# A change to a kernel

A Trainium2 kernel in raw Bass. Each change is traced through the code before it is run; then its result is given, and at the end why.

## The inputs

From the reference program:

~~~python
D_MODEL = 1024
BATCH = 1
SEQ = 128
DEPTH = 2
DEC_BATCH = 1
DEC_SEQ = 512
PAST_LEN = 128
GRID_W = 64
A_HEADS = 8
A_QK_DIM = 64
A_V_DIM = 128
A_WIDTH = A_HEADS * A_V_DIM
ROPE_BASE = 10000.0
Q_BLOCK = 128
POOL_WINDOWS = (2, 4, 8, 16)
POOL_GROUP = 128
POOL_WIDTH = len(POOL_WINDOWS) * POOL_GROUP
CONV_WIDTH = 512
CONV_K = 31
N_BRANCH = 3
N_EXPERTS = 16
EXPERT_FF = 1024
CAPACITY_FACTOR = 2
Q_COLS = A_HEADS * 2 * A_QK_DIM
K_COLS = A_HEADS * 2 * A_QK_DIM
V_COLS = A_WIDTH
CONV_IN = 2 * CONV_WIDTH
IN_WIDTH = Q_COLS + K_COLS + V_COLS + POOL_WIDTH + CONV_IN
SPLIT_POINTS = (Q_COLS, Q_COLS + K_COLS, Q_COLS + K_COLS + V_COLS, Q_COLS + K_COLS + V_COLS + POOL_WIDTH)
EPS = 1e-6
kernel_name = "hybrid_diffattn_pool_conformer_ec_moe_diffusion_step"
~~~

The reference program's inputs, by name, type and shape:

~~~text
x_prompt: float32 [1, 128, 1024]
x_sample: float32 [1, 512, 1024]
c: float32 [1, 1024]
cache_k: float32 [1, 2, 128, 8, 2, 64]
cache_v: float32 [1, 2, 128, 8, 128]
c_ctx: float32 [1024]
rms1_g: float32 [2, 1024]
rms2_g: float32 [2, 1024]
w_ada: float32 [2, 1024, 6144]
b_ada: float32 [2, 6144]
w_in: float32 [2, 1024, 4608]
q_norm_g: float32 [2, 64]
k_norm_g: float32 [2, 64]
lam_vec: float32 [2, 4, 64]
subln_g: float32 [2, 128]
w_proj_a: float32 [2, 1024, 1024]
pool_w: float32 [2, 4, 128, 128]
pool_scale: float32 [2, 512]
w_proj_b: float32 [2, 512, 1024]
conv_w: float32 [2, 31, 512]
conv_b: float32 [2, 512]
conv_ln_g: float32 [2, 512]
conv_ln_b: float32 [2, 512]
w_proj_c: float32 [2, 512, 1024]
w_gate: float32 [2, 1024, 3072]
b_gate: float32 [2, 3072]
w_out: float32 [2, 1024, 1024]
w_router: float32 [2, 1024, 16]
w1: float32 [2, 16, 1024, 1024]
w3: float32 [2, 16, 1024, 1024]
w2: float32 [2, 16, 1024, 1024]
~~~

## The kernel

This version passes the check below. Parts that the changes do not touch are left out, as marked.

~~~python
from contextlib import ExitStack, contextmanager
import numpy as np
import concourse.bass as bass
from concourse import mybir
F32 = mybir.dt.float32
F32R = mybir.dt.float32r
ACT = mybir.ActivationFunctionType
ALU = mybir.AluOpType
AX = mybir.AxisListType
P = 128
D = 1024
KT = D // P
LAT, CTX = 512, 128
TOK = LAT + CTX
HALF = TOK // 2
TT = TOK // P
# ... lines 17 to 19 left out
CW = 256
EXPERTS, FF = 16, 1024
CAP_LAT, CAP_CTX = 2 * LAT // EXPERTS, 2 * CTX // EXPERTS
# ... lines 23 to 25 left out
GROUPS = 4
TAPS, CPAD = 31, 15
CLEN = CPAD + LAT + CPAD + CTX + CPAD
CRUN = LAT + CPAD + CTX
PPAD = 8
PLEN = PPAD + LAT + PPAD + CTX + PPAD
PRUN = LAT + PPAD + CTX
Q0, K0, V0, POOL0, CONVA0, CONVB0 = 0, 1024, 2048, 3072, 3584, 4096
EW = 512
EK = 4
RING = 4
CHUNKS = [(0, 0, 0, 0), (0, 4, 0, 0), (1, 0, 0, 1), (1, 4, 0, 1), (0, 0, 1, 2), (0, 4, 1, 2), (1, 0, 1, 3), (1, 4, 1, 3),
# ... lines 38 to 43 stand in the diff
for _name, _n in (("rms1", 8), ("rms2", 8), ("b_ada", 48), ("pool_scale", 4), ("conv_b", 4), ("ln_g", 4),
                  ("ln_b", 4), ("b_gate", 24), ("subln", 1), ("conv_w", 4 * TAPS), ("router", 8 * 16),
                  ("lam_vec", 256), ("lam_init", 1), ("one_minus", 1),
                  ("pool_w", 512)):
# ... lines 48 to 51 left out
class Seen:
    def __init__(self, eng, name, settled):
        self.eng, self.name, self.n, self.base, self.settled = eng, name, {}, {}, settled
    def settle(self):
        self.eng.sem_inc(self.settled, 1)
# ... lines 57 to 60 left out
    def loop(self, what, count):
# ... lines 62 to 64 left out
        self.settle()
# ... lines 66 to 77 left out
def build(nc, x_prompt, x_sample, cvecs, cache_k, cache_v, small, gains_in, w_ada, w_in, w_proj_a, w_proj_b,
# ... lines 79 to 81 left out
    with ctx:
# ... lines 83 to 92 left out
        mm_ = sb("m", [P, KT, TOK], r_m)
        xtok = sb("xtok", [P, TT, D], r_m)
        sg = sb("conv_gate", [P, GROUPS, TOK], r_m)
# ... lines 96 to 120 left out
        ck = sb("cache_k_tok", [P, CW], r_ring + 94208 + 2560)
        raw = sb("raw", [P, 2, KT, CW], r_raw)
        affw = sb("affw", [EXPERTS, TOK], r_raw)
        cum = sb("cum", [EXPERTS, TOK], r_raw + 2560)
        mask = sb("mask", [EXPERTS, TOK], r_raw + 5120)
        zc = sb("zc", [P, GROUPS + 1, CLEN], r_t2)
        brp = sb("pool_branch", [P, GROUPS, TOK], r_t2 + 13728)
        up = sb("up", [P, GROUPS, PLEN], r_t2 + 23968)
        pt1 = sb("pool_t1", [P, PLEN], r_t2 + 34592)
        pt2 = sb("pool_t2", [P, PLEN], r_t2 + 37248)
        qk_t = sb("qk_t", [P, 2, TOK + TOK + CTX], r_t2 + 23968)
# ... lines 132 to 137 left out
        ident = sb("ident", [P, P], region(512))
# ... lines 139 to 144 left out
        pos = sb("pos", [P, TT, EXPERTS + 1], region(352))
        aff = sb("aff", [P, TT, EXPERTS], region(320))
        st = sb("stats", [P, 64], region(256))
        sel = sb("column_of_ones", [P, 2 * HEADS], region(64))
        top8 = sb("top8", [EXPERTS, 8], region(32))
        r_v = region(6656)
        vb = sb("v_pair", [P, TT + 1, CW], r_v)
# ... lines 152 to 156 left out
        ps = ctx.enter_context(nc.psum_tensor("ps", [P, 8, 512], F32))
        flat = ps[:].rearrange("p b n -> p (b n)")
        ada_ps = ps[:, 7, 0:96].rearrange("p (m c) -> p m c", c=2)
        def small_at(name):
            a, b = SMALL[name]
            return sm[:, a:b]
# ... lines 163 to 169 stand in the diff
        xs_high xs_out ye_hi ye_lo scat scat_out layer_done m_ready ada_out out_ps out_sb y_out attn_free d_done
        dve act pool settled""".split()
        s = {n: ctx.enter_context(nc.semaphore("s_" + n)) for n in names}
        assert len(set(names)) == len(names)
# ... lines 174 to 177 left out
        def _(sp):
            seen = Seen(sp, "sp", s["settled"])
            sp.dma_start(ident[:], ident_in).then_inc(s["const_in"], 16)
# ... lines 181 to 184 left out
            sp.sem_inc(s["raw_free0"], 1)
            sp.sem_inc(s["raw_free1"], 1)
            def chunk(slot, *parts):
                sp.wait_ge(s[f"raw_free{slot}"], seen(f"raw_free{slot}"))
                for dst, src in parts:
                    sp.dma_start(dst, src).then_inc(s[f"raw_full{slot}"], 16)
# ... lines 191 to 201 left out
            with seen.loop("layer", DEPTH) as l:
# ... lines 203 to 218 left out
                with seen.loop("merge", 2) as m:
                    for i, (q, b) in enumerate(MERGE):
# ... lines 221 to 223 left out
                        else:
                            src = (pb_v, pc_v)[b - 1][l, 2 * m + q]
# ... lines 226 to 253 left out
        def _(pool):
# ... lines 255 to 263 left out
            pool.sem_inc(s["small_free"], 1)
            pool.sem_inc(s["attn_free"], 1)
            pool.sem_inc(s["newk_free"], 1)
            pool.sem_inc(s["newv_free"], 1)
            def link(ins):
                ins.then_inc(s["pool"], 1)
                pool.wait_ge(s["pool"], seen("pool"))
            with seen.loop("layer", DEPTH) as l:
# ... lines 272 to 275 left out
                seen.settle()
                pool.dma_start(inv[:], inv_in.partition_broadcast(P)).then_inc(s["pool_in"], 16)
                for a in (0, CPAD + LAT, CLEN - CPAD):
                    nc.gpsimd.memset(zc[:, 1:, a:a + CPAD], 0.0)
                for n, a in enumerate((0, PPAD + LAT, PLEN - PPAD)):
                    ins = nc.gpsimd.memset(up[:, :, a:a + PPAD], 0.0)
# ... lines 282 to 284 left out
                pool.wait_ge(s["up_ready"], seen("up_ready", 2))
                for g in range(GROUPS):
                    src, dst = up[:, g], pt1
                    link(nc.gpsimd.tensor_tensor(dst[:, 1:PLEN], src[:, 0:PLEN - 1], src[:, 1:PLEN], ALU.add))
                    lo, hi = 1, PLEN
                    cur, nxt = pt1, pt2
                    for j in range(g):
                        w = 1 << j
                        lo, hi = lo + w, hi - w
                        link(nc.gpsimd.tensor_tensor(nxt[:, lo:hi], cur[:, lo - w:hi - w], cur[:, lo + w:hi + w], ALU.add))
                        cur, nxt = nxt, cur
                    link(nc.gpsimd.tensor_tensor(nxt[:, PPAD:PPAD + PRUN], cur[:, PPAD:PPAD + PRUN], inv[:, g], ALU.mult))
# ... lines 297 to 303 stand in the diff
                pool.dma_start(rope_s[:], sin_in).then_inc(s["table_in"], 16)
                pool.dma_start(gains[:], gains_in[l]).then_inc(s["table_in"], 16)
                with seen.loop("pair", PAIRS) as g:
                    pool.wait_ge(s["attn_free"], seen("attn_free"))
                    seen.settle()
                    pool.dma_start(ck[:], ck_v[l, g]).then_inc(s["cache_in"], 16)
                    seen.settle()
                    pool.dma_start(vb[:, 4, :], cv_v[l, g]).then_inc(s["cache_in"], 16)
                    for u in range(2):
                        pool.wait_ge(s["qkt2"], seen("qkt2"))
                        nc.gpsimd.tensor_tensor(qk_a[:], qk_a[:], qk_b[:], ALU.add).then_inc(s["roped"], 1)
                        pool.wait_ge(s["roped"], seen("roped"))
                        seen.settle()
                        pool.dma_start(nk_v[l, 2 * g + u], qk_a[:, 4 * CW + P:5 * CW]).then_inc(s["newk_out"], 16)
                        pool.wait_ge(s["newk_out"], seen("newk_out", 16))
                        pool.sem_inc(s["newk_free"], 1)
                    pool.wait_ge(s["v_ready"], seen("v_ready", 2))
                    seen.settle()
                    pool.dma_start(nv_v[l, g], vb[:, 5, :]).then_inc(s["newv_out"], 16)
                    pool.wait_ge(s["newv_out"], seen("newv_out", 16))
                    pool.sem_inc(s["newv_free"], 1)
        def qkT_evac(act, seen, u):
            act.wait_ge(s["qkT"], seen("qkT"))
# ... lines 327 to 332 stand in the diff
                if m == 0:
                    act.wait_ge(s["aT"], seen("aT"))
                src = ps[:, 3 * m:3 * m + 2, 0:HALF] if t < 4 else ps[:, 3 * m, 0:CTX]
                dst = probs[:, m].rearrange("p (a n) -> p a n", a=2) if t < 4 else probs[:, m, 0:CTX]
                nc.scalar.activation(dst, src, ACT.Exp, scale=SCALE, bias=st[:, 36 + m:37 + m],
                                     accum_out=st[:, 40 + m:41 + m]).then_inc(s["expd"], 1)
            act.wait_ge(s["aT"], seen("aT", 0) + 1)
            act.wait_ge(s["av"], seen("av"))
            if t < 4:
                nc.scalar.copy(at_[:].rearrange("p a n -> p (a n)"), flat[:, 6 * 512:6 * 512 + TOK]).then_inc(s["aT_out"], 1)
            else:
                nc.scalar.copy(at_[:, 0], ps[:, 6, 0:P]).then_inc(s["aT_out"], 1)
        @block.scalar
        def _(act):
            seen = Seen(act, "act", s["settled"])
            def link(ins):
                ins.then_inc(s["act"], 1)
                act.wait_ge(s["act"], seen("act"))
            def split_high(slot, rslot):
                act.wait_ge(s[f"raw_full{rslot}"], seen(f"raw_full{rslot}", 32))
                act.wait_ge(s[f"split_free{slot}"], seen(f"split_free{slot}"))
                nc.scalar.copy(w_hi[:, slot], raw[:, rslot]).then_inc(s["hi_done"], 1)
            def skip_raw(rslot, n=1):
                seen(f"raw_full{rslot}", 32 * n)
# ... lines 357 to 365 stand in the diff
                    ada_out(2, ada_row, 8)
                act.wait_ge(s["mods_ready"], seen("mods_ready"))
                for k in range(KT):
                    act.wait_ge(s["tnorm"], seen("tnorm"))
                    for c, (a, b) in ((1, (0, LAT)), (0, (LAT, TOK))):
                        ins = nc.scalar.activation(mm_[:, k, a:b], mm_[:, k, a:b], ACT.Identity,
                                                   scale=coef[:, k, c:c + 1], bias=mods[:, shift + k, c:c + 1])
                    ins.then_inc(s["hnorm"], 1)
            act.wait_ge(s["const_in"], 64)
            nc.scalar.activation(cs[:], cs[:], ACT.Silu).then_inc(s["cs_ready"], 1)
            for k in range(KT):
                act.wait_ge(s["tr_in"], seen("tr_in"))
                b = 2 * (k % 2)
                nc.scalar.copy(x[:, k], flat[:, b * 512:b * 512 + TOK]).then_inc(s["tr_out"], 1)
            act.wait_ge(s["tr_out"], seen("tr_out", KT))
            with seen.loop("layer", DEPTH) as l:
# ... lines 382 to 384 left out
                for k in range(KT):
                    act.wait_ge(s["hnorm"], seen("hnorm"))
                    ins = nc.scalar.copy(h_hi[:, k], mm_[:, k])
# ... lines 388 to 391 left out
                split_high(0, 0)
                split_high(1, 1)
                act.wait_ge(s["hready"], seen("hready"))
                for n in range(3):
                    for u in range(2):
# ... lines 397 to 410 stand in the diff
                for g in range(GROUPS):
                    act.wait_ge(s["poolmm"], seen("poolmm"))
                    b = 2 * (g % 2)
                    nc.scalar.mul(brp[:, g], flat[:, b * 512:b * 512 + TOK],
                                  small_at("pool_scale")[:, g:g + 1]).then_inc(s["pool_br"], 1)
                split_high(0, 0)
                with seen.loop("pair", PAIRS) as g:
                    split_high(1, 0)
                    skip_raw(1, 2)
                    seen("ada", 3)
                    for u in range(2):
                        act.wait_ge(s["proj"], seen("proj"))
                        act.wait_ge(s["newk_free"], seen("newk_free"))
                        nc.scalar.activation(qk_a[:], flat[:, 1536 * u:1536 * u + 1280], ACT.Square).then_inc(s["qksq"], 1)
                        act.wait_ge(s["qkss"], seen("qkss"))
                        nc.scalar.activation(st[:, 8:28], st[:, 8:28], ACT.Sqrt).then_inc(s["qksqrt"], 1)
                        if u == 0:
                            split_high(0, 0)
                            skip_raw(1)
                            qkT_evac(act, seen, 0)
                    act.wait_ge(s["proj"], seen("proj"))
# ... lines 432 to 441 stand in the diff
                            exp_unit(act, seen, t)
                        act.wait_ge(s["av"], seen("av", 0) + 1)
                        nc.scalar.copy(ot[:, 2 * g + u, 0:LAT], ps[:, 2, :])
                        nc.scalar.copy(ot[:, 2 * g + u, LAT:TOK], ps[:, 5, 0:CTX]).then_inc(s["o_out"], 1)
                act.wait_ge(s["o_out"], seen("o_out", 2 * PAIRS))
                act.wait_ge(s["newk_free"], seen("newk_free", 0) + 1)
                act.wait_ge(s["newv_free"], seen("newv_free", 0) + 1)
                for h in range(HEADS):
                    nc.scalar.activation(mm_[:, h], ot[:, h], ACT.Square).then_inc(s["o_sq"], 1)
# ... lines 451 to 453 left out
                for j in range(GROUPS):
                    nc.scalar.activation(mm_[:, j, 0:LAT], zc[:, j, 0:LAT], ACT.Square)
                    nc.scalar.activation(mm_[:, j, LAT:TOK], zc[:, j, LAT + CPAD:CRUN], ACT.Square).then_inc(s["ln_sq"], 1)
# ... lines 457 to 459 left out
                for j in range(GROUPS):
                    for a, b, z in ((0, LAT, 0), (LAT, TOK, CPAD)):
                        ins = nc.scalar.activation(brc[:, j, a:b], zc[:, j, a + z:b + z], ACT.Silu,
                                                   scale=small_at("ln_g")[:, j:j + 1], bias=small_at("ln_b")[:, j:j + 1])
                    ins.then_inc(s["branch_c"], 1)
                seen("branch_c", GROUPS)
                with seen.loop("merge", 2) as m:
                    for i, (q, b) in enumerate(MERGE):
                        split_high((i + 1) % 2, 0)
# ... lines 469 to 471 left out
                        for j in range(2):
                            for h in range(2):
                                ins = nc.scalar.activation(sigd[:, 2 * j + h], ps[:, 2 * j + h, 0:HALF], ACT.Sigmoid,
                                                           bias=sm[:, bass.ds(4 * m + (SMALL["b_gate"][0] + 8 * b + 2 * q + j), 1)])
                        ins.then_inc(s["sig"], 1)
                        act.wait_ge(s["sig"], seen("sig"))
                        act.sem_inc(s["set_free0"], 1)
                        seen("proj")
# ... lines 480 to 489 stand in the diff
                nc.scalar.activation(aff[:], aff[:], ACT.Exp).then_inc(s["rt_b"], 1)
                for t in range(TT):
                    act.wait_ge(s["h2tok_ps"], seen("h2tok_ps"))
                    b = 2 * (t % 2)
                    nc.scalar.copy(t_hi[:, t], flat[:, b * 512:b * 512 + D]).then_inc(s["h2tok_hi"], 1)
                def high(n, done):
# ... lines 496 to 499 left out
                    nc.scalar.copy(m_hi[:, r], m_raw[:, r]).then_inc(s["m_high"], 1)
                def silu(c):
                    nc.scalar.activation(hid[:], ps[0:SLOTS, 2 * c, :], ACT.Silu).then_inc(s["silu"], 1)
                def turned_high(c):
                    act.wait_ge(s["hid_t"], seen("hid_t"))
                    nc.scalar.copy(ht_hi[:, 4 * c:4 * c + 4], ps[:, 6 + c, :].rearrange("p (k n) -> p k n", k=4)[:, :, 0:SLOTS]).then_inc(s["ht_high"], 1)
                def rows_out():
                    act.wait_ge(s["xg_ps"], seen("xg_ps"))
                    nc.scalar.copy(xg[:], flat[0:SLOTS, 0:D]).then_inc(s["xg_out"], 1)
                    act.wait_ge(s["xs_ps"], seen("xs_ps"))
                    nc.scalar.copy(xs_hi[:], ps[:, 2:4, :].rearrange("p b (k n) -> p (b k) n", k=4)[:, :, 0:SLOTS]).then_inc(s["xs_high"], 1)
                def expert(last):
# ... lines 512 to 523 left out
                    nc.scalar.copy(ptk[:, LAT:TOK], ps[0:SLOTS, 6, 0:CTX]).then_inc(s["pt_out"], 1)
# ... lines 525 to 543 left out
            for t in range(TT):
                act.wait_ge(s["out_ps"], seen("out_ps"))
                b = 2 * (t % 2)
                nc.scalar.copy(xtok[:, t], flat[:, b * 512:b * 512 + D]).then_inc(s["out_sb"], 1)
        @block.vector
        def _(dve):
            seen = Seen(dve, "dve", s["settled"])
            def link(ins):
                ins.then_inc(s["dve"], 1)
                dve.wait_ge(s["dve"], seen("dve"))
# ... lines 554 to 562 left out
            def split_low(slot, rslot):
# ... lines 564 to 567 left out
                dve.sem_inc(s[f"raw_free{rslot}"], 1)
            def norm():
                dve.wait_ge(s["ss"], seen("ss"))
                nc.vector.tensor_scalar(row[:].rearrange("p (a n) -> p a n", a=2), ps[:, 0:2, 0:HALF], 1.0 / D, EPS,
                                        ALU.mult, ALU.add).then_inc(s["row_a"], 1)
                dve.wait_ge(s["row_b"], seen("row_b"))
                link(nc.vector.reciprocal(row[:], row[:]))
                for k in range(KT):
                    nc.vector.tensor_tensor(mm_[:, k], x[:, k], row[:], ALU.mult).then_inc(s["tnorm"], 1)
# ... lines 577 to 583 left out
            dve.sem_inc(s["set_free0"], 1)
            dve.sem_inc(s["set_free1"], 1)
            dve.sem_inc(s["merged"], 1)
            dve.sem_inc(s["scat_out"], 1)
            with seen.loop("layer", DEPTH) as l:
                dve.wait_ge(s["small_in"], seen("small_in", 16))
                lv = small_at("lam_vec").rearrange("p (a b n) -> p a b n", a=2, b=2)
                link(nc.vector.tensor_tensor(row2[:, 0:128].rearrange("p (a n) -> p a n", a=2), lv[:, :, 0, :], lv[:, :, 1, :], ALU.mult))
# ... lines 592 to 597 left out
                for k in range(KT):
                    dve.wait_ge(s["row_c"], seen("row_c"))
                    ins = nc.vector.tensor_tensor(h_lo[:, k], mm_[:, k], h_hi[:, k].bitcast(F32), ALU.subtract)
                ins.then_inc(s["hready"], 1)
                dve.wait_ge(s["lam_b"], seen("lam_b"))
                link(nc.vector.scalar_tensor_tensor(st[:, 4:5], st[:, 3:4], small_at("lam_init"), st[:, 2:3], ALU.subtract, ALU.subtract))
                link(nc.vector.tensor_tensor(st[:, 5:6], small_at("subln"), small_at("one_minus"), ALU.mult))
                split_low(0, 0)
                split_low(1, 1)
                for n in range(3):
                    for u in range(2):
                        if n < 2:
# ... lines 610 to 622 stand in the diff
                dve.wait_ge(s["ada_t"], seen("ada_t"))
                add_mods(16, 24)
                dve.wait_ge(s["table_in"], seen("table_in", 48))
                for g, tab in enumerate((rope_c, rope_s)):
                    v = tab[:].rearrange("p (t n) -> p t n", n=CW)
                    link(nc.vector.tensor_tensor(v, v, gains[:, g:g + 1, :].to_broadcast([P, TT, CW]), ALU.mult))
                split_low(0, 0)
                with seen.loop("pair", PAIRS) as g:
                    taps = [0]
                    def conv(n):
                        for _ in range(n):
# ... lines 634 to 637 left out
                            src = zc[:, bass.ds(g + 1, 1), j:j + CRUN].rearrange("p a n -> p (a n)")
                            dst = zc[:, bass.ds(g, 1), 0:CRUN].rearrange("p a n -> p (a n)")
                            if j == 0:
                                link(nc.vector.tensor_scalar(dst, src, w, sm[:, bass.ds(g + SMALL["conv_b"][0], 1)], ALU.mult, ALU.add))
                            else:
                                link(nc.vector.scalar_tensor_tensor(dst, src, w, dst, ALU.mult, ALU.add))
# ... lines 644 to 648 left out
                    for u in range(2):
                        main = flat[:, 1536 * u:1536 * u + 1280]
                        dve.wait_ge(s["qksq"], seen("qksq"))
                        link(nc.vector.tensor_reduce(st[:, 8:28], qk_a[:].rearrange("p (a n) -> p a n", n=HD), AX.X, ALU.add))
                        nc.vector.tensor_scalar(st[:, 8:28], st[:, 8:28], 1.0 / HD, EPS, ALU.mult, ALU.add).then_inc(s["qkss"], 1)
                        dve.wait_ge(s["qksqrt"], seen("qksqrt"))
# ... lines 655 to 662 left out
                        nc.vector.tensor_tensor(b4[:, :, 1], m4[:, :, 0], s4[:, :, 1], ALU.mult).then_inc(s["qkt2"], 1)
# ... lines 664 to 670 left out
                    for u in range(2):
                        for t in range(TT):
                            n = TOK if t < 4 else CTX
                            for m in range(2):
                                dve.wait_ge(s["s_done"], seen("s_done"))
                                src = ps[:, 3 * m:3 * m + 2, 0:HALF] if t < 4 else ps[:, 3 * m, 0:CTX]
                                link(nc.vector.tensor_reduce(st[:, 44 + m:45 + m], src, AX.XY if t < 4 else AX.X, ALU.max))
                                nc.vector.tensor_scalar(st[:, 36 + m:37 + m], st[:, 44 + m:45 + m], -SCALE, None, ALU.mult).then_inc(s["maxd"], 1)
                            dve.wait_ge(s["expd"], seen("expd", 2))
# ... lines 680 to 682 left out
                            nc.vector.scalar_tensor_tensor(probs[:, 0, 0:n], probs[:, 0, 0:n], st[:, 48:49], probs[:, 1, 0:n],
                                                           ALU.mult, ALU.add).then_inc(s["a_ready"], 1)
# ... lines 685 to 687 left out
                nc.vector.tensor_scalar(row[0:HEADS].rearrange("p (a n) -> p a n", a=2), ps[0:HEADS, 0:2, 0:HALF], 1.0 / DV, EPS,
                                        ALU.mult, ALU.add).then_inc(s["o_var"], 1)
# ... lines 690 to 697 left out
                for h in range(HEADS):
                    b = 2 * (h % 2)
                    dve.wait_ge(s["o_ss"], seen("o_ss"))
                    nc.vector.scalar_tensor_tensor(ot[:, h].rearrange("p (a n) -> p a n", a=2), ot[:, h].rearrange("p (a n) -> p a n", a=2),
                                                   st[:, 5:6], ps[:, b:b + 2, 0:HALF], ALU.mult, ALU.mult).then_inc(s["o_norm"], 1)
                dve.wait_ge(s["ln_sum"], seen("ln_sum"))
                dve.wait_ge(s["ln_d"], seen("ln_d"))
                nc.vector.tensor_scalar(row2[:], flat[:, 6 * 512:6 * 512 + TOK], 1.0 / 512, EPS, ALU.mult, ALU.add).then_inc(s["ln_var"], 1)
# ... lines 706 to 713 left out
                with seen.loop("merge", 2) as m:
                    for i, (q, b) in enumerate(MERGE):
# ... lines 716 to 718 left out
                        if i % 3 == 0:
                            nc.vector.tensor_tensor(merged4[:, 2 * m + q], ps[:, 4:8, 0:HALF], sigd[:], ALU.mult).then_inc(s["merged"], 1)
                            dve.wait_ge(s["merged"], seen("merged") + 1)
                        else:
                            nc.vector.tensor_tensor(prod[:], ps[:, 4:8, 0:HALF], sigd[:], ALU.mult).then_inc(s["merged"], 1)
                            dve.wait_ge(s["merged"], seen("merged") + 1)
                            link(nc.vector.tensor_tensor(merged4[:, 2 * m + q], merged4[:, 2 * m + q], prod[:], ALU.add))
                        dve.sem_inc(s["set_free1"], 1)
                dve.sem_inc(s["m_ready"], 1)
                for k in range(KT):
                    dve.wait_ge(s["mg_high"], seen("mg_high"))
                    nc.vector.tensor_tensor(h_lo[:, k], mm_[:, k], h_hi[:, k].bitcast(F32), ALU.subtract).then_inc(s["mg_low"], 1)
                for c in range(4):
                    u = c % 2
                    if c < 3:
                        split_low((c + 1) % 2, (c + 1) % 2)
                    dve.wait_ge(s["proj"], seen("proj"))
                    for j in range(2):
                        ct = 2 * c + j
# ... lines 738 to 750 stand in the diff
                link(nc.vector.tensor_reduce(st[:, 8:13], aff[:], AX.X, ALU.add))
                link(nc.vector.reciprocal(st[:, 8:13], st[:, 8:13]))
                nc.vector.tensor_tensor(aff[:], aff[:], st[:, 8:13].unsqueeze(2).to_broadcast([P, TT, EXPERTS]), ALU.mult).then_inc(s["aff_r"], 1)
                dve.sem_inc(s["small_free"], 1)
                dve.wait_ge(s["affT"], seen("affT"))
                link(nc.vector.tensor_copy(affw[:], flat[0:EXPERTS, 5 * 512:5 * 512 + TOK]))
                for a, b, rounds, tag in ((0, LAT, CAP_LAT // 8, "top_lat"), (LAT, TOK, CAP_CTX // 8, "top_ctx")):
                    with seen.loop(tag, rounds) as i:
                        link(nc.vector.max(top8[:], affw[:, a:b]))
                        seen.settle()
                        link(nc.vector.match_replace(affw[:, a:b], top8[:], affw[:, a:b], -1.0))
                link(nc.vector.tensor_scalar(mask[:], affw[:], 0.0, None, ALU.is_lt))
                link(nc.vector.memset(affw[:], 1.0))
                nc.vector.tensor_tensor_scan(cum[:, 0:LAT], affw[:, 0:LAT], mask[:, 0:LAT], 0.0, ALU.mult, ALU.add)
                link(nc.vector.tensor_tensor_scan(cum[:, LAT:TOK], affw[:, LAT:TOK], mask[:, LAT:TOK], float(CAP_LAT), ALU.mult, ALU.add))
                link(nc.vector.tensor_tensor(cum[:], cum[:], mask[:], ALU.mult))
                nc.vector.tensor_scalar(cum[:], cum[:], -1.0, None, ALU.add).then_inc(s["topk"], 1)
# ... lines 768 to 782 left out
                def gate_up(c):
                    dve.wait_ge(s["silu"], seen("silu"))
                    dve.wait_ge(s["mdone"], seen("mdone", 0) + 4 * c + 4)
                    nc.vector.tensor_tensor(hid[:], hid[:], ps[0:SLOTS, 2 * c + 1, :], ALU.mult).then_inc(s["hidd"], 1)
# ... lines 787 to 794 left out
                def expert(e, last):
# ... lines 796 to 812 left out
                    nc.vector.scalar_tensor_tensor(ye_lo[:], flat[0:SLOTS, 4 * 512:6 * 512], st[0:SLOTS, 32:33], ye_hi[:].bitcast(F32),
                                                   ALU.mult, ALU.subtract).then_inc(s["ye_lo"], 1)
                    if not last:
                        low(3)
                    for i in range(KT):
# ... lines 818 to 820 left out
                        nc.vector.scalar_tensor_tensor(x[:, i, 0:LAT], ps[:, LATBANK[i], :], mods[:, 40 + i, 1:2], x[:, i, 0:LAT],
                                                       ALU.mult, ALU.add).then_inc(s["scat_out"], 1)
# ... lines 823 to 832 left out
                with seen.loop("experts", EXPERTS - 1) as e:
                    expert(e, False)
                expert(EXPERTS - 1, True)
                dve.sem_inc(s["layer_done"], 1)
        @block.tensor
        def _(pe):
            seen = Seen(pe, "pe", s["settled"])
            pe.sem_inc(s["split_free0"], 1)
            pe.sem_inc(s["split_free1"], 1)
            pe.sem_inc(s["aT"], 1)
            pe.sem_inc(s["av"], 1)
            def three(out, wh, wl, xh, xl, first, last):
                pe.matmul(out, wh, xh, start=first, stop=False, skip_group_check=True)
                pe.matmul(out, wh, xl, start=False, stop=False, skip_group_check=True)
                return pe.matmul(out, wl, xh, start=False, stop=last, skip_group_check=True)
            def wait_split(slot):
# ... lines 849 to 855 stand in the diff
                    for c, (a, b) in enumerate(cuts):
                        if release and (j, c) == (0, 1):
                            release()
                        for k in range(KT):
                            ins = three(ps[:, 4 * u + 2 * j + c, 0:b - a], w_hi[:, slot, k, j * P:(j + 1) * P],
                                        w_lo[:, slot, k, j * P:(j + 1) * P], h_hi[:, k, a:b], h_lo[:, k, a:b], k == 0, k == KT - 1)
                ins.then_inc(s["proj"], 1)
            def out_first(slot, u):
                for k in range(KT):
                    pe.wait_ge(s["mg_low"], seen("mg_low"))
                    for j in range(2):
                        for c, (a, b) in enumerate(halves):
# ... lines 868 to 870 left out
            def feature_raw(rslot, u, cuts, src, kt):
                for j in range(2):
                    for c, (a, b) in enumerate(cuts):
                        for k in range(kt):
                            ins = pe.matmul(ps[:, 4 * u + 2 * j + c, 0:b - a], raw[:, rslot, k, j * P:(j + 1) * P],
                                            src[:, k, a:b], start=(k == 0), stop=(k == kt - 1))
                ins.then_inc(s["proj"], 1)
            def ada(a, rslot):
# ... lines 879 to 885 left out
                pe.sem_inc(s[f"raw_free{rslot}"], 1)
            def ada_wide(at, rslot):
                pe.wait_ge(s[f"raw_full{rslot}"], seen(f"raw_full{rslot}", 32))
                for k in range(KT):
                    ins = pe.matmul(flat[0:2, bass.ds(at, CW)], cs[:, k, :], raw[:, rslot, k, :], start=(k == 0), stop=(k == KT - 1))
                ins.then_inc(s["ada"], 1)
                pe.wait_ge(s["ada"], seen("ada"))
                pe.sem_inc(s[f"raw_free{rslot}"], 1)
            def turn_ada(src, a, b):
                pe.wait_ge(s["ada_row"], seen("ada_row"))
                seen.settle()
                for m in range(a, b):
                    ins = pe.transpose(ada_ps[:, m, :], src[:, (m - a) * P:(m - a + 1) * P], ident[0:2, 0:2])
                ins.then_inc(s["ada_t"], 1)
            def sum_squares(n_in, sem_in):
                for k in range(n_in):
                    pe.wait_ge(s[sem_in], seen(sem_in))
                    for c, (a, b) in enumerate(halves):
                        ins = pe.matmul(ps[:, c, 0:HALF], ones[:], mm_[:, k, a:b], start=(k == 0), stop=(k == n_in - 1), skip_group_check=True)
                ins.then_inc(s["ss"], 1)
# ... lines 906 to 912 stand in the diff
                ins.then_inc(s["proj"], 1)
                pe.wait_ge(s["proj"], seen("proj", 0))
                pe.sem_inc(s[f"split_free{slot}"], 1)
            def turn_qk(u):
                pe.wait_ge(s["roped"], seen("roped"))
                for b in range(2):
                    if b == 1:
                        pe.wait_ge(s["ada_out"], seen("ada_out"))
                    for t in range(4):
                        pe.transpose(ps[:, 6 + b, t * P:(t + 1) * P], qk_a[:, t * CW + b * P:t * CW + (b + 1) * P], ident[:])
# ... lines 923 to 928 stand in the diff
                    if i:
                        pe.wait_ge(s["expd"], seen("expd"))
                    q = qk_t[64 * m:64 * m + 64, u, t * P:(t + 1) * P]
                    if t < 4:
                        for c in range(2):
                            ins = pe.matmul(ps[:, 3 * m + c, 0:HALF], q, qk_t[64 * m:64 * m + 64, u, TOK + c * HALF:TOK + (c + 1) * HALF],
                                            start=True, stop=True)
                    else:
                        ins = pe.matmul(ps[:, 3 * m, 0:CTX], q, qk_t[64 * m:64 * m + 64, u, 2 * TOK:2 * TOK + CTX], start=True, stop=True)
                    ins.then_inc(s["s_done"], 1)
            def turn_probs(i):
# ... lines 940 to 942 left out
                for c in range(nk):
                    ins = pe.transpose(flat[:, 6 * 512 + c * P:6 * 512 + (c + 1) * P], probs[:, 0, c * P:(c + 1) * P], ident[:])
# ... lines 945 to 957 left out
            for k in range(KT):
# ... lines 959 to 961 left out
                for t in range(TT):
                    ins = pe.transpose(flat[:, b * 512 + t * P:b * 512 + (t + 1) * P], xtok[:, t, k * P:(k + 1) * P], ident[:])
# ... lines 964 to 966 left out
            with seen.loop("layer", DEPTH) as l:
                sum_squares(KT, "sq")
                with seen.loop("ada1", 4) as i:
                    for u in range(2):
                        ada_wide(CW * (2 * i + u) + 2 * 512, u)
# ... lines 972 to 975 left out
                pe.wait_ge(s["hready"], seen("hready"))
                pe.wait_ge(s["ada_out"], seen("ada_out"))
                with seen.loop("conv_pool", 3) as i:
# ... lines 979 to 985 stand in the diff
                pe.sem_inc(s["set_free0"], 1)
                pe.sem_inc(s["set_free1"], 1)
                with seen.loop("ada2", 2) as i:
                    for u in range(2):
                        ada_wide(CW * (2 * i + u) + 4 * 512, u)
                for g in range(GROUPS):
# ... lines 992 to 995 left out
                    pw = small_at("pool_w")[:, g * P:(g + 1) * P]
                    pe.matmul(ps[:, b, :], pw, up[:, g, PPAD:PPAD + LAT], start=True, stop=True)
                    pe.matmul(ps[:, b + 1, 0:CTX], pw, up[:, g, 2 * PPAD + LAT:2 * PPAD + TOK], start=True, stop=True).then_inc(s["poolmm"], 1)
# ... lines 999 to 1001 left out
                with seen.loop("pair", PAIRS) as g:
# ... lines 1003 to 1011 left out
                    wait_split(0)
                    seen("raw_full0", 32)
                    seen("proj")
# ... lines 1015 to 1031 stand in the diff
                        values(i)
                    pe.wait_ge(s["av"], seen("av", 10) + 1)
                    pe.sem_inc(s["attn_free"], 1)
                    pe.wait_ge(s["expd"], seen("expd", 2))
                    pe.wait_ge(s["o_out"], seen("o_out"))
                for h in range(HEADS):
                    pe.wait_ge(s["o_sq"], seen("o_sq"))
                    for c, (a, e) in enumerate(halves):
                        ins = pe.matmul(ps[0:HEADS, c, 0:HALF], sel[:, HEADS - h:2 * HEADS - h], mm_[:, h, a:e],
                                        start=(h == 0), stop=(h == HEADS - 1), skip_group_check=True)
                ins.then_inc(s["o_ss"], 1)
                pe.wait_ge(s["conv_done"], seen("conv_done"))
                for j in range(GROUPS):
                    pe.matmul(ps[:, 4, :], ones[:], zc[:, j, 0:LAT], start=(j == 0), stop=(j == GROUPS - 1), skip_group_check=True)
                    ins = pe.matmul(ps[:, 5, 0:CTX], ones[:], zc[:, j, LAT + CPAD:CRUN], start=(j == 0), stop=(j == GROUPS - 1), skip_group_check=True)
# ... lines 1047 to 1064 left out
                with seen.loop("merge", 2) as m:
                    def release(slot):
                        pe.wait_ge(s["proj"], seen("proj", 0) - 1)
                        pe.sem_inc(s["raw_free1"], 1)
                        pe.sem_inc(s[f"split_free{slot}"], 1)
                    for i, (q, b) in enumerate(MERGE):
# ... lines 1071 to 1082 left out
                        src, kt = ((ot, KT), (brp, GROUPS), (brc, GROUPS))[b]
                        feature_raw(1, 1, halves, src, kt)
                    pe.wait_ge(s["proj"], seen("proj", 0))
                    pe.sem_inc(s["raw_free1"], 1)
                    pe.sem_inc(s["split_free1"], 1)
                for c in range(4):
# ... lines 1089 to 1093 left out
                    if c == 0:
                        out_first(u, u)
                    else:
                        feature_split(u, u, halves)
# ... lines 1098 to 1111 stand in the diff
                        pe.wait_ge(s["h2tok_lo"], seen("h2tok_lo"))
                    b = 2 * (t % 2)
                    for k in range(KT):
                        ins = pe.transpose(flat[:, b * 512 + k * P:b * 512 + (k + 1) * P], mm_[:, k, t * P:(t + 1) * P], ident[:])
                    ins.then_inc(s["h2tok_ps"], 1)
                    if t == 1:
                        pe.wait_ge(s["aff_r"], seen("aff_r"))
                        for c in range(TT):
                            ins = pe.transpose(flat[0:EXPERTS, 5 * 512 + c * P:5 * 512 + (c + 1) * P], aff[:, c, :], ident[:])
                        ins.then_inc(s["affT"], 1)
                        pe.wait_ge(s["topk"], seen("topk"))
                        seen.settle()
                        for c in range(TT):
                            ins = pe.transpose(ps[:, 7, c * EXPERTS:(c + 1) * EXPERTS], cum[:, c * P:(c + 1) * P], ident[0:EXPERTS, 0:EXPERTS])
# ... lines 1126 to 1210 left out
def constants():
    ident = np.eye(P, dtype=np.float32)
# ... lines 1213 to 1230 left out
def kernel(**inputs):
# ... lines 1232 to 1255 left out
    ident, cos, sin, cnt, slot = constants()
# ... lines 1257 to 1278 left out
~~~

## The check

Each version is built for the chip and then run in the instruction-level simulator with its race detector on. The run must end, and the outputs must be finite and agree with the reference within bounds. A version can fail by a data race, a semaphore race, a deadlock, NaN or inf, wrong values, a read of memory that it has not written, or a refusal by the build. The simulator fills memory that was never written with NaN and refuses most reads of bytes that still belong to an earlier tile.

## Change 1, to the kernel above

~~~diff
--- before.py
+++ after.py
@@ -38,6 +38,7 @@
           (2, 0, 0, 4), (2, 0, 1, 5), (2, 4, 0, 4), (2, 4, 1, 5)]
 NCH = len(CHUNKS)
 MERGE = [(q, b) for q in range(2) for b in (1, 0, 2)]
+PIECES = ((0, 0, HALF, 1), (1, HALF, LAT, 1), (1, LAT, TOK, 2))
 LATBANK = (4, 5, 0, 1, 0, 1, 4, 5)
 SMALL = {}
 _at = 0
@@ -163,7 +164,7 @@
         names = """raw_full0 raw_full1 raw_free0 raw_free1 hi_done split0 split1 split_free0 split_free1 proj
         set_free0 set_free1 const_in x_in small_in small_free tr_in tr_out sq ss row_a row_b row_c tnorm hnorm hready
         cs_ready ada ada_row ada_t mods_ready lam_a lam_b lam_c z_ready pads up_ready pool_in pooled poolmm pool_br table_in
-        table_ready qksq qkss qksqrt qkxn qkt2 roped qkT qkT_out newk_out newv_out newk_free newv_free v_ready cache_in s_done expd
+        table_ready qksq qkss qksqrt qkxn qkt2 roped qkT qkT_out newk_out newv_out newk_free newv_free v_ready cache_in s_done expd logits_out logits_t
         maxd a_ready aT aT_out av o_out conv_done ln_sum ln_d ln_sq ln_var ln_sqrt ln_n branch_c o_sq o_ss o_var
         o_sqrt o_inv o_norm mg_high mg_low sig merged xo_done logits rt_a rt_b aff_r affT topk posT pos_r h2tok_ps h2tok_hi h2tok_lo
         mfull0 mfull1 mfull2 mfull3 m_high msplit mdone silu hidd hid_t ht_high ht_out picked pt_ps pt_out xg_ps xg_out xs_ps
@@ -297,7 +298,7 @@
                     nc.gpsimd.tensor_tensor(up[:, g, PPAD:PPAD + PRUN], nxt[:, PPAD:PPAD + PRUN],
                                             up[:, g, PPAD:PPAD + PRUN], ALU.subtract).then_inc(s["pooled"], 1)
                     pool.wait_ge(s["pooled"], seen("pooled"))
-                pool.wait_ge(s["z_ready"], seen("z_ready", 4))
+                pool.wait_ge(s["z_ready"], seen("z_ready", 2))
                 seen.settle()
                 pool.dma_start(rope_c[:], cos_in).then_inc(s["table_in"], 16)
                 seen.settle()
@@ -327,6 +328,9 @@
             nc.scalar.copy(qk_t[:, u, 0:2 * TOK].rearrange("p (a n) -> p a n", a=2)[:, :, 0:LAT], ps[:, 6:8, :])
             nc.scalar.copy(qk_t[:, u, :].rearrange("p (a n) -> p a n", n=P)[:, 4:11:6, :],
                            ps[:, 2 + 3 * u, 256:512].rearrange("p (a n) -> p a n", a=2)).then_inc(s["qkT_out"], 1)
+            if u == 0:
+                act.wait_ge(s["qkT"], seen("qkT"))
+                nc.scalar.copy(qk_t[:, :, 1152:1280], ps[:, 2, 0:CW].rearrange("p (u n) -> p u n", u=2)).then_inc(s["qkT_out"], 1)
         def exp_unit(act, seen, t):
             for m in range(2):
                 act.wait_ge(s["maxd"], seen("maxd"))
@@ -357,9 +361,12 @@
             def ada_out(bank, dst, chunks):
                 act.wait_ge(s["ada"], seen("ada", chunks))
                 nc.scalar.copy(dst[:], flat[0:2, bank * 512:bank * 512 + CW * chunks]).then_inc(s["ada_row"], 1)
+            def squares(a, b):
+                for k in range(a, b):
+                    nc.scalar.activation(mm_[:, k], x[:, k], ACT.Square).then_inc(s["sq"], 1)
             def norm(shift):
-                for k in range(KT):
-                    nc.scalar.activation(mm_[:, k], x[:, k], ACT.Square).then_inc(s["sq"], 1)
+                if shift == 0:
+                    squares(0, KT)
                 act.wait_ge(s["row_a"], seen("row_a"))
                 nc.scalar.activation(row[:], row[:], ACT.Sqrt).then_inc(s["row_b"], 1)
                 if shift == 0:
@@ -397,14 +404,14 @@
                         if n < 2:
                             split_high(u, u)
                         act.wait_ge(s["proj"], seen("proj"))
-                        lat = ps[:, 4 * u:4 * u + 4, :].rearrange("p (j h) q -> p j h q", h=2)[:, :, 0, :]
-                        cx = ps[:, 4 * u:4 * u + 4, 0:CTX].rearrange("p (j h) q -> p j h q", h=2)[:, :, 1, :]
                         if n == 0:
-                            nc.scalar.activation(sg[:, 2 * u:2 * u + 2, 0:LAT], lat, ACT.Sigmoid)
-                            nc.scalar.activation(sg[:, 2 * u:2 * u + 2, LAT:TOK], cx, ACT.Sigmoid).then_inc(s[f"set_free{u}"], 1)
+                            nc.scalar.activation(sg[:, 2 * u:2 * u + 2].rearrange("p j (h q) -> p (j h) q", h=2), ps[:, 4 * u:4 * u + 4, 0:HALF],
+                                                 ACT.Sigmoid).then_inc(s[f"set_free{u}"], 1)
                         if n == 2:
-                            nc.scalar.copy(up[:, 2 * u:2 * u + 2, PPAD:PPAD + LAT], lat)
-                            nc.scalar.copy(up[:, 2 * u:2 * u + 2, 2 * PPAD + LAT:2 * PPAD + TOK], cx).then_inc(s["up_ready"], 1)
+                            for h, a, e, pad in PIECES:
+                                src = ps[:, 4 * u:4 * u + 4, :].rearrange("p (j h) q -> p j h q", h=2)[:, :, h, a - h * HALF:e - h * HALF]
+                                ins = nc.scalar.copy(up[:, 2 * u:2 * u + 2, pad * PPAD + a:pad * PPAD + e], src)
+                            ins.then_inc(s["up_ready"], 1)
                 skip_raw(0, 2)
                 skip_raw(1, 2)
                 ada_out(4, ada_row2, 4)
@@ -432,10 +439,8 @@
                     act.wait_ge(s["newv_free"], seen("newv_free"))
                     nc.scalar.copy(vb[:, 0:4, :], flat[:, 0:1024].rearrange("p (t n) -> p t n", n=CW)).then_inc(s["v_ready"], 1)
                     nc.scalar.copy(vb[:, 5, :], flat[:, 1024:1280]).then_inc(s["v_ready"], 1)
+                    split_high(0, 0)
                     qkT_evac(act, seen, 1)
-                    act.wait_ge(s["qkT"], seen("qkT"))
-                    nc.scalar.copy(qk_t[:, :, 1152:1280], ps[:, 6, 0:CW].rearrange("p (u n) -> p u n", u=2)).then_inc(s["qkT_out"], 1)
-                    split_high(0, 0)
                     act.wait_ge(s["qkT_out"], seen("qkT_out", 3))
                     for u in range(2):
                         for t in range(TT):
@@ -480,10 +485,12 @@
                 act.wait_ge(s["m_ready"], seen("m_ready"))
                 for k in range(KT):
                     nc.scalar.copy(h_hi[:, k], mm_[:, k]).then_inc(s["mg_high"], 1)
-                for c in (1, 2, 3):
-                    split_high(c % 2, c % 2)
+                for c in range(4):
+                    if c < 3:
+                        split_high((c + 1) % 2, (c + 1) % 2)
+                    act.wait_ge(s["xo_done"], seen("xo_done"))
+                    squares(2 * c, 2 * c + 2)
                 seen("proj", 4)
-                act.wait_ge(s["xo_done"], seen("xo_done"))
                 norm(24)
                 seen("hnorm", KT)
                 act.wait_ge(s["rt_a"], seen("rt_a"))
@@ -610,13 +617,13 @@
                             split_low(u, u)
                         if n == 1:
                             dve.wait_ge(s["proj"], seen("proj", 3 if u == 0 else 1))
-                            lat = ps[:, 4 * u:4 * u + 4, :].rearrange("p (j h) q -> p j h q", h=2)[:, :, 0, :]
-                            cx = ps[:, 4 * u:4 * u + 4, 0:CTX].rearrange("p (j h) q -> p j h q", h=2)[:, :, 1, :]
                             if u == 0:
                                 dve.wait_ge(s["pads"], seen("pads"))
-                            nc.vector.tensor_tensor(zc[:, 2 * u + 1:2 * u + 3, CPAD:CPAD + LAT], lat, sg[:, 2 * u:2 * u + 2, 0:LAT], ALU.mult).then_inc(s["z_ready"], 1)
-                            nc.vector.tensor_tensor(zc[:, 2 * u + 1:2 * u + 3, 2 * CPAD + LAT:CLEN - CPAD], cx, sg[:, 2 * u:2 * u + 2, LAT:TOK], ALU.mult).then_inc(s["z_ready"], 1)
-                            dve.wait_ge(s["z_ready"], seen("z_ready", 2))
+                            for h, a, e, pad in PIECES:
+                                src = ps[:, 4 * u:4 * u + 4, :].rearrange("p (j h) q -> p j h q", h=2)[:, :, h, a - h * HALF:e - h * HALF]
+                                ins = nc.vector.tensor_tensor(zc[:, 2 * u + 1:2 * u + 3, pad * CPAD + a:pad * CPAD + e], src, sg[:, 2 * u:2 * u + 2, a:e], ALU.mult)
+                            ins.then_inc(s["z_ready"], 1)
+                            dve.wait_ge(s["z_ready"], seen("z_ready"))
                             dve.sem_inc(s[f"set_free{u}"], 1)
                 seen("proj", 2)
                 seen("ada", 4)
@@ -738,13 +745,15 @@
                         for col, h, a, e in ((1, 0, 0, HALF), (1, 1, HALF, LAT), (0, 1, LAT, TOK)):
                             ins = nc.vector.scalar_tensor_tensor(x[:, ct, a:e], ps[:, 4 * u + 2 * j + h, a - h * HALF:e - h * HALF],
                                                                  mods[:, 16 + ct, col:col + 1], x[:, ct, a:e], ALU.mult, ALU.add)
-                    link(ins)
+                    ins.then_inc(s["xo_done"], 1)
+                    dve.wait_ge(s["xo_done"], seen("xo_done"))
                     dve.sem_inc(s[f"set_free{u}"], 1)
-                dve.sem_inc(s["xo_done"], 1)
                 coefficients(32, "rms2")
                 norm()
                 dve.wait_ge(s["logits"], seen("logits"))
-                lg = ps[:, 4, 0:TT * EXPERTS].rearrange("p (t e) -> p t e", e=EXPERTS)
+                nc.vector.tensor_copy(cum[:].rearrange("p (a n) -> p a n", a=2), ps[0:EXPERTS, 4:6, 0:HALF]).then_inc(s["logits_out"], 1)
+                dve.wait_ge(s["logits_t"], seen("logits_t"))
+                lg = ps[:, 7, 0:TT * EXPERTS].rearrange("p (t e) -> p t e", e=EXPERTS)
                 link(nc.vector.tensor_reduce(st[:, 8:13], lg, AX.X, ALU.max))
                 nc.vector.tensor_tensor(aff[:], lg, st[:, 8:13].unsqueeze(2).to_broadcast([P, TT, EXPERTS]), ALU.subtract).then_inc(s["rt_a"], 1)
                 dve.wait_ge(s["rt_b"], seen("rt_b"))
@@ -849,7 +858,6 @@
                 pe.wait_ge(s[f"split{slot}"], seen(f"split{slot}"))
             def wait_set(u):
                 pe.wait_ge(s[f"set_free{u}"], seen(f"set_free{u}"))
-            seq = ((0, LAT), (LAT, TOK))
             halves = ((0, HALF), (HALF, TOK))
             def feature_split(slot, u, cuts, release=None):
                 for j in range(2):
@@ -906,7 +914,7 @@
             def token_major(slot, off, last_wait=False):
                 for t in range(TT):
                     if last_wait and t == 4:
-                        pe.wait_ge(s["qkT_out"], seen("qkT_out"))
+                        pe.wait_ge(s["qkT_out"], seen("qkT_out", 2))
                     for k in range(KT):
                         ins = three(flat[:, off + t * CW:off + (t + 1) * CW], h_hi[:, k, t * P:(t + 1) * P], h_lo[:, k, t * P:(t + 1) * P],
                                     w_hi[:, slot, k, :], w_lo[:, slot, k, :], k == 0, k == KT - 1)
@@ -923,6 +931,11 @@
                 for b in range(2):
                     ins = pe.transpose(ps[:, 2 + 3 * u, 256 + b * P:256 + (b + 1) * P], qk_a[:, 4 * CW + b * P:4 * CW + (b + 1) * P], ident[:])
                 ins.then_inc(s["qkT"], 1)
+                if u == 0:
+                    pe.wait_ge(s["cache_in"], seen("cache_in", 32))
+                    for i in range(2):
+                        ins = pe.transpose(ps[:, 2, i * P:(i + 1) * P], ck[:, i * P:(i + 1) * P], ident[:])
+                    ins.then_inc(s["qkT"], 1)
             def scores(i, ms):
                 u, t = divmod(i, TT)
                 for m in ms:
@@ -979,7 +992,7 @@
                     for u in range(2):
                         wait_split(u)
                         wait_set(u)
-                        feature_split(u, u, seq)
+                        feature_split(u, u, halves)
                         pe.wait_ge(s["proj"], seen("proj"))
                         pe.sem_inc(s[f"split_free{u}"], 1)
                 pe.wait_ge(s["up_ready"], seen("up_ready", 2))
@@ -1015,17 +1028,13 @@
                     token_major(0, 0, True)
                     ada(None, 1)
                     turn_qk(1)
-                    pe.wait_ge(s["qkT_out"], seen("qkT_out"))
-                    pe.wait_ge(s["cache_in"], seen("cache_in", 32))
-                    for u in range(2):
-                        ins = pe.transpose(ps[:, 6, u * P:(u + 1) * P], ck[:, u * P:(u + 1) * P], ident[:])
-                    ins.then_inc(s["qkT"], 1)
-                    pe.wait_ge(s["qkT_out"], seen("qkT_out"))
                     pe.wait_ge(s["v_ready"], seen("v_ready", 2))
                     scores(0, (0, 1))
                     for i in range(2 * TT):
                         if i + 1 < 2 * TT:
                             scores(i + 1, (0,))
+                        if i == 0:
+                            pe.wait_ge(s["qkT_out"], seen("qkT_out"))
                         turn_probs(i)
                         if i + 1 < 2 * TT:
                             scores(i + 1, (1,))
@@ -1098,14 +1107,21 @@
                     pe.wait_ge(s["proj"], seen("proj", 0))
                     pe.sem_inc(s[f"split_free{u}"], 1)
                 pe.sem_inc(s["d_done"], 1)
+                seen("xo_done", 3)
                 pe.wait_ge(s["xo_done"], seen("xo_done"))
                 sum_squares(KT, "sq")
-                pe.wait_ge(s["hnorm"], seen("hnorm", 2 * KT))
+                seen("hnorm", KT)
+                for k in range(KT):
+                    pe.wait_ge(s["hnorm"], seen("hnorm"))
+                    for c, (a, b) in enumerate(halves):
+                        ins = pe.matmul(ps[0:EXPERTS, 4 + c, 0:HALF], small_at("router")[:, k * EXPERTS:(k + 1) * EXPERTS], mm_[:, k, a:b],
+                                        start=(k == 0), stop=(k == KT - 1), skip_group_check=True)
+                ins.then_inc(s["logits"], 1)
+                pe.wait_ge(s["logits_out"], seen("logits_out"))
+                seen.settle()
                 for t in range(TT):
-                    for k in range(KT):
-                        ins = pe.matmul(ps[:, 4, t * EXPERTS:(t + 1) * EXPERTS], mm_[:, k, t * P:(t + 1) * P],
-                                        small_at("router")[:, k * EXPERTS:(k + 1) * EXPERTS], start=(k == 0), stop=(k == KT - 1))
-                ins.then_inc(s["logits"], 1)
+                    ins = pe.transpose(ps[:, 7, t * EXPERTS:(t + 1) * EXPERTS], cum[:, t * P:(t + 1) * P], ident[0:EXPERTS, 0:EXPERTS])
+                ins.then_inc(s["logits_t"], 1)
                 pe.wait_ge(s["row_a"], seen("row_a"))
                 for t in range(TT):
                     if t >= 2:
~~~

### Trace

1. The hunks, in order.
 - PIECES added: (half, start, end, pad) = (0,0,320,1), (1,320,512,1), (1,512,640,2).
 - Semaphores logits_out and logits_t added.
 - Pool: z_ready wait 4 becomes 2.
 - qkT_evac: for u=0, a second qkT wait and a copy of ps bank 2 columns 0:256 into qk_t[:, :, 1152:1280].
 - Act: squares(a,b) split out; norm squares only for shift 0.
 - Act conv/pool: sigmoid in halves; up copied by PIECES.
 - Act pair: split_high(0,0) moves before qkT_evac(1); the old cache copy from bank 6 goes.
 - Act merge-out: per chunk c, split_high, xo_done wait, squares(2c,2c+2).
 - DVE: zc by PIECES, one z_ready per u; xo_done per chunk; logits copied to cum, lg read from bank 7.
 - PE: seq removed; token_major waits qkT_out by 2; turn_qk(0) transposes ck; feature_split by halves; ck block removed and a qkT_out wait placed at i==0; router matmul transposed, then transposes of cum.

2. PIECES geometry. HALF is 320. Piece 1 reads bank half 1 at 0:192, piece 2 at 192:320. zc destinations: 15:335, 335:527, then 30+512=542:670. CLEN = 15+512+15+128+15 = 685, so CLEN-CPAD = 670. The old second range was 542:670. For up: 8:328, 328:520, 528:656, against old 528:656. Layout is unchanged. The sigmoid's output view is p (j h) q with q=320 and its input [P,4,320] from four banks; both shapes are [P,4,320]. All match.

3. Can the end semaphores of these triples stand for the earlier pieces? z_ready is on the last of three vector ops. The Trainium skill says VectorE's queue is strict FIFO, and the page on PSUM says updates fire on instruction completion; the old sigmoid pair already put the increment on the last. z_ready per layer is now 2, Pool waits 2, DVE waits 1 each. Two DVE increments, each self-waited, so Pool's 2 is exact. The loop over n and u has z_ready only at n==1. Other users of z_ready are not printed; the changed pool line names the total. DVE reads of sg follow proj 3 for u=0: proj 1,2 (n=0), 3 (n=1,u=0). Does that cover the Sigmoid? PE's third group needs set_free0, incremented by the sigmoid, so proj 3 implies sigmoid 0. For u=1, the fourth needs set_free1. sg[2u:2u+2] is covered.

4. PE feature_split with halves: ps[:, 4u+2j+c, 0:320], 320 fp32 within a bank. Is seq still used anywhere? Its printed uses were feature_split(u,u,seq) only; ranges left out cannot be read. The removed definition is a deliberate companion of this change.

5. turn_qk(0): transposes write banks 6,7, then bank 2 cols 256:512 (2+3·0), then qkT+1. Next PE waits cache_in 32 and transposes ck into bank 2 columns 0:256, qkT+1. Question: what else lives in bank 2 columns 0:256? Projection u=0 occupies flat 0:1280, that is banks 0, 1 and bank 2 columns 0:256. u=1 starts at 1536 = bank 3. So the ck transposes overwrite the u=0 projection's tile t=4. It is dead by then if DVE has finished reading main: turn_qk(0) waits roped, which Pool increments after qkt2, the last DVE op of u=0 that reads main. The earlier Act Square read fed qksq. So ordered.

6. Bank 2 collision: ACT qkT_evac(0) reads bank 2 cols 256:512 after the first qkT while PE may be writing bank 2 cols 0:256 for ck. The act lines: wait qkT (value 1), copy banks 6:8, copy ps[:, 2, 256:512]. PE, after posting qkT 1, needs only cache_in 32 and then issues transposes into bank 2. Those cache DMAs were started at the pair's start, so cache_in is long met. Nothing holds PE off until ACT's copy of bank 2 has completed. The question is whether the race detector counts same-bank, disjoint columns. The Trainium skill, PSUM page, says a TensorE write against a ScalarE read in the same bank × quadrant collides at disjoint columns too, raising PSUM_COLLISION. Time: after qkT 1, ACT first copies 1024 columns from banks 6:8, about a microsecond; PE's two transposes take well under that. So in likely timing the transposes finish before ACT reaches bank 2, yet no semaphore orders the two.

7. Does any other wait order them? PE between the two qkT posts: only the cache_in wait. cache_in is a Pool DMA semaphore. ACT posts qkT_out only after its bank 2 read. Therefore the read at 256:512 and the write at 0:256 are unordered in the program. Did the earlier kernel put unordered accesses in one bank? Old PE waited qkT_out in token_major, ahead of turn_qk(1), and again in the ck block before writing bank 6, showing the care taken there. For u=1 turn_qk writes bank 5 256:512, separately.

8. Second wait: act.wait_ge(qkT, seen) takes 1 then 2, and PE is qkT's sole poster, in queue order; turn_qk(1) posts the third. Per pair 3 qkT, as before (2 turns + ck). qkT_out: u=0 posts 2, u=1 posts 1, three total; token_major consumes 2, the i==0 wait consumes 1; Act waits 3. Counts agree. token_major reaching t==4 writes bank 2 cols 0:256 after qkT_out 2, so the ck copy is closed. Tiles t=0..3 write banks 0 and 1 only.

9. scores(0) reads qk_t[u=0] and the cache section before qkT_out of u=1; u=0 was complete at qkT_out 2. scores(1) still u=0. turn_probs writes banks 6,7 after the third. v_ready precedes the evac of u=1 on Act; scores write banks 0,1,3,4, while Act's qkT_evac(1) reads bank 5 256:512. Scores(i,1) use banks 3 and 4. No overlap. Act's move of split_high(0,0) ahead of the evac waits raw_full0 and split_free0; token_major posts split_free0 after its proj, before turn_qk(1), so no cycle appears.

10. Squares per chunk: DVE posts xo_done after updating x[:, 2c..2c+1]; squares write mm_[:, 2c..] . Is mm_ still read? h_lo reads mm_ in mg_low for all k, before DVE's chunk loop, and h_hi copies precede on Act. PE reads h_hi and h_lo. Closed. xo_done: DVE posts 4, each followed by its own wait; Act waits 1 apiece; PE skips 3 and waits 4. Act split_high(1) before xo_done 1, split_low in DVE before proj: no cycle.

11. Router: out ps[0:16, 4+c, 0:320], lhsT router [128,16], rhs mm_ [128,320]. Banks 4,5 hold chunk 3's output, read by DVE before xo_done 4, which PE waits. DVE's copy into cum as [16,2,320] = 16×640. cum lives at r_raw+2560, and raw is an SP DMA destination; hence the raw chunks must not be reloading. Before, cum was first written at top-k, still after the last split of raw. Logits come after all four projections, and the layout previously permitted affw there soon after. Which chunk loads follow is in left-out SP lines. PE then transposes cum [16,128] with ident[0:16,0:16] to bank 7 columns, ada_ps columns 0:96 of bank 7 having been evacuated earlier. Later topk transposes write bank 7 after topk, following DVE's reads of lg. hnorm: old 2·KT, now skips KT then waits one each; equal.

12. Forecast: the counts, shapes and handovers hold. The one unordered pair is PE's ck transpose into bank 2 columns 0:256 against ACT's read of bank 2 columns 256:512, after the same qkT increment. It shares a bank and all four quadrants, and no semaphore separates it. A detector that takes PSUM banks as the unit reports it in the first pair iteration, before any output is compared. The expected failure is a PSUM bank conflict.

Verdict before the run: it fails with a data race (chance of passing: 30 in 100).

### Result

The version failed with a data race.

~~~text
PsumBankConflict: PSUM bank conflict (core 0): Activation READ(ps) and the earlier PE WRITE(ps) both use PSUM bank 2, partitions 0-31, and nothing orders them: the earlier instruction is PE instruction #1044 and engine Activation is only synchronized with PE instructions through #1042.
Prior Instruction I-4972 :  PE Matmult out=[dt.float32@ps_set+1152:[[4096, 128], [1, 128]]] in=[dt.float32@ident_95_set:[[128, 128], [1, 128]], dt.float32@cache_k_tok_78_set+128:[[256, 128], [1, 128]]] start_tensor_calc=True stop_tensor_calc=True is_transpose=True tile_size=(128, 128) tile_position=(0, 0)  update:S[s_qkT]++1
Current Instruction I-1310 : ACT TensorCopy out=[dt.float32@qk_t_88_set+512:[[2816, 128], [768, 2], [1, 128]]] in=[dt.float32@ps_set+1280:[[4096, 128], [1, 256]]]  update:S[s_qkT_out]++1
~~~

## Trying a fix

Steps 6 and 7 found this fault. PE instruction #1044 is the second `ck` transpose, at ps+1152 in bank 2; Activation's read at ps+1280, the copy of columns 256:512 into `qk_t`, is synchronized with PE only through #1042. A repair must place both `ck` transposes before the `qkT` increment that releases that read.

~~~diff
--- before.py
+++ after.py
@@ -330,5 +330,4 @@
                            ps[:, 2 + 3 * u, 256:512].rearrange("p (a n) -> p a n", a=2)).then_inc(s["qkT_out"], 1)
             if u == 0:
-                act.wait_ge(s["qkT"], seen("qkT"))
                 nc.scalar.copy(qk_t[:, :, 1152:1280], ps[:, 2, 0:CW].rearrange("p (u n) -> p u n", u=2)).then_inc(s["qkT_out"], 1)
         def exp_unit(act, seen, t):
@@ -931,10 +930,9 @@
                 for b in range(2):
                     ins = pe.transpose(ps[:, 2 + 3 * u, 256 + b * P:256 + (b + 1) * P], qk_a[:, 4 * CW + b * P:4 * CW + (b + 1) * P], ident[:])
-                ins.then_inc(s["qkT"], 1)
                 if u == 0:
                     pe.wait_ge(s["cache_in"], seen("cache_in", 32))
                     for i in range(2):
                         ins = pe.transpose(ps[:, 2, i * P:(i + 1) * P], ck[:, i * P:(i + 1) * P], ident[:])
-                    ins.then_inc(s["qkT"], 1)
+                ins.then_inc(s["qkT"], 1)
             def scores(i, ms):
                 u, t = divmod(i, TT)
~~~

One `qkT` increment now follows every transpose into banks 6, 7 and 2, so all three Activation copies start after PE's writes; `token_major` still waits for two `qkT_out` before it rewrites bank 2. Both sides count two `qkT` per pair. The earlier `cache_in` wait depends only on DMAs issued at the pair's start. A `qkT` waiter in left-out lines, or a later fault in the router's reuse of `cum` and bank 7, could still fail the run. Chance of passing: 77 in 100.

The patched version passed the check.

The run confirms the order: one `qkT` now follows both `ck` transposes, and the simulator, not a chip, ran it. The patch cures the fault. The try's "A repair must place" is too strict: making PE wait, before it transposes `ck`, until ACT has finished its read of bank 2 would also order the two accesses. The patch gives up an overlap: for u=0 ACT's copies of banks 6 and 7 now also wait for `cache_in` and the `ck` transposes. The forecast's worry about a `qkT` waiter in left-out lines was a guess, and the pass shows no harm from it. No other printed place needs the same mend.

## Why change 1 failed

The Trainium skill's page on PSUM gives the rule: a TensorE write and a ScalarE read in one bank × quadrant collide even at disjoint columns. Before the change PE waited for `qkT_out` and then transposed `ck` into bank 6, so ACT's evacuation was over.

A chip would be exposed as well, with `PSUM_COLLISION` and mostly wrong data for the reader. That needs the two accesses to overlap in time, and whether they would here was not run.

The trace in hindsight. The trace's forecast was right, by the right cause. Steps 6 and 7 decided it, and they hold. The result also settles step 6's question whether disjoint columns of one bank count.

The recounts of the deciding handovers hold: the failing version posts three `qkT_out` per pair, consumed 2 + 1 on PE and 3 on ACT. The patched version keeps these; only `qkT` falls from three per pair to two.

Step 6's timing is a guess and the verdict does not need it. Steps 4 and 11 rest partly on left-out lines: other uses of `seq`, and the SP loads over `cum`. The patched version keeps both hunks and passes, so in the check they did no harm.

To carry over. When a PE write is moved into a PSUM bank whose other columns another engine evacuates, check that a semaphore orders that write against the evacuating read, because the conflict goes by bank and quadrant, not by column.
